# A change to a kernel

A Trainium2 kernel in Tile. Each change is traced through the code before it is run; then its result is given, and at the end why.

## The inputs

From the reference program:

~~~python
D_MODEL = 1024
BATCH = 1
SEQ = 512
DEPTH = 1
GRID_W = 64
CTX_LEN = 256
N_MIX_GROUPS = 4
D_GROUP = D_MODEL // N_MIX_GROUPS
D_MIX = N_MIX_GROUPS * D_GROUP
A_HEADS = 4
A_QK = 32
A_V = D_GROUP // A_HEADS
Q_BLOCK = 128
ROPE_BASE = 10000.0
B_HEADS = 4
B_DIM = D_GROUP // B_HEADS
WIN_R = 8
WIN_C = 16
POOL_SIZES = (2, 4, 8, 16)
POOL_CH = D_GROUP // len(POOL_SIZES)
HY_CH = D_GROUP
HY_ORDER = 2
HY_SHORT = 3
HY_BANDS = 16
HY_EMB = 1 + 2 * HY_BANDS
HY_HIDDEN = 64
HY_SIN_FREQ = 1.0
HY_MIN_DECAY = math.log(1e-2) / 1.5
HY_MAX_DECAY = math.log(1e-2) / 0.3
D_IN = 2 * A_HEADS * 2 * A_QK + A_HEADS * A_V + 3 * B_HEADS * B_DIM + D_GROUP + (HY_ORDER + 1) * HY_CH
N_EXPERTS = 16
N_EXPERT_GROUPS = 4
TOPK_GROUPS = 1
TOP_K = 2
D_EXPERT = 512
EPS = 1e-6
kernel_name = 'hybrid_diffusion_parallel_heads_moe'
F32 = jnp.float32
_drawn_inputs = setup_inputs
def setup_inputs(seed: int = 0) -> dict:
    key = jax.random.key(seed)
    ks = iter(jax.random.split(key, 40))
    def nrm(shape, s):
        return s * jax.random.normal(next(ks), shape, F32)
    return {
        'x': nrm((BATCH, SEQ, D_MODEL), 1.0),
        'c': nrm((BATCH, D_MODEL), 1.0),
        'ctx': nrm((BATCH, CTX_LEN, D_MODEL), 1.0),
        'c_ctx': nrm((D_MODEL,), 1.0),
        'norm1_g': 1.0 + nrm((DEPTH, D_MODEL), 0.1),
        'norm2_g': 1.0 + nrm((DEPTH, D_MODEL), 0.1),
        'ada_w': nrm((DEPTH, D_MODEL, 6 * D_MODEL), 0.5 * D_MODEL ** -0.5),
        'ada_b': nrm((DEPTH, 6 * D_MODEL), 0.02),
        'w_in': nrm((DEPTH, D_MODEL, D_IN), D_MODEL ** -0.5),
        'w_out': nrm((DEPTH, D_MIX, D_MODEL), D_MIX ** -0.5),
        'a_lambda': nrm((DEPTH, 4, A_QK), 0.1),
        'a_subln_g': 1.0 + nrm((DEPTH, A_V), 0.1),
        'b_rpb': nrm((DEPTH, B_HEADS, 2 * WIN_R - 1, 2 * WIN_C - 1), 0.1),
        'pool_w': nrm((DEPTH, len(POOL_SIZES), POOL_CH, POOL_CH), POOL_CH ** -0.5),
        'pool_scale': 1.0 + nrm((DEPTH, D_GROUP), 0.1),
        'hy_short_w': nrm((DEPTH, HY_SHORT, (HY_ORDER + 1) * HY_CH), 0.5),
        'hy_short_b': nrm((DEPTH, (HY_ORDER + 1) * HY_CH), 0.02),
        'hy_f_w1': nrm((DEPTH, HY_EMB, HY_HIDDEN), HY_EMB ** -0.5),
        'hy_f_b1': nrm((DEPTH, HY_HIDDEN), 0.1),
        'hy_f_w2': nrm((DEPTH, HY_HIDDEN, HY_HIDDEN), HY_HIDDEN ** -0.5),
        'hy_f_b2': nrm((DEPTH, HY_HIDDEN), 0.1),
        'hy_f_w3': nrm((DEPTH, HY_HIDDEN, HY_ORDER * 2 * HY_CH), HY_HIDDEN ** -0.5),
        'hy_f_b3': nrm((DEPTH, HY_ORDER * 2 * HY_CH), 0.1),
        'hy_skip': nrm((DEPTH, HY_ORDER, HY_CH), 0.5),
        'router_w': nrm((D_MODEL, N_EXPERTS), D_MODEL ** -0.5),
        'router_b': nrm((N_EXPERTS,), 0.01),
        'moe_w1': nrm((DEPTH, N_EXPERTS, D_MODEL, D_EXPERT), D_MODEL ** -0.5),
        'moe_w3': nrm((DEPTH, N_EXPERTS, D_MODEL, D_EXPERT), D_MODEL ** -0.5),
        'moe_w2': nrm((DEPTH, N_EXPERTS, D_EXPERT, D_MODEL), D_EXPERT ** -0.5),
        'final_g': 1.0 + nrm((D_MODEL,), 0.1),
    }
def setup_inputs(seed=0):
    import zlib
    import numpy as np
    out = dict(_drawn_inputs(seed))
    spreads = {}
    factors = {'a_lambda': 8.0, 'b_rpb': 32.416, 'a_subln_g': 3.203, 'pool_scale': 3.227}
    for name, (base, spread) in spreads.items():
        noise = np.random.default_rng([zlib.crc32(name.encode()), seed]).standard_normal(out[name].shape)
        drawn = base * np.exp(spread * noise) if base else spread * noise
        out[name] = jnp.asarray(drawn.astype(out[name].dtype))
    for name, factor in factors.items():
        out[name] = (out[name] * factor).astype(out[name].dtype)
    return out
~~~

## The kernel

This version passes the check below. Parts that the changes do not touch are left out, as marked.

~~~python
import math
from contextlib import ExitStack
import concourse.bass as bass
import concourse.tile as tile
from concourse import mybir
from concourse._compat import with_exitstack
F32 = mybir.dt.float32
F32R = mybir.dt.float32r
I32 = mybir.dt.int32
AF = mybir.ActivationFunctionType
ALU = mybir.AluOpType
AX = mybir.AxisListType
PSUM = bass.MemoryType.PSUM
DRAM = bass.MemoryType.DRAM
S = 512
CTX = 256
D = 1024
NE = 16
EPS = 1e-6
ND, ND_LO = 2, 2
NS = NE + ND
NX = 8
NSM = 8
BIG = 1.0e30
TWO_PI_INV = 1.0 / (2.0 * math.pi)
MAGIC = 12582912.0
PI_A = 6.28125
PI_B = 0.0019350051879882812
PI_C = 3.0199159819567e-07
PI_MAX = 3.1415925
C_ID, C_ROT, C_BONE, C_ONES, C_LT = 0, 128, 256, 384, 512
C_IOTA = 640
C_TOK = 768
C_BEF = 772
C_VAL = 788
C_KEY = 796
NC_A = 812
OOB = 1024.0
HALF = 0.49609375
W_WIN = (0, 8, 24, 32)
@with_exitstack
def tile_hybrid_block(ctx, tc, ins, out):
    nc = tc.nc
    V, A, G, T, SY = nc.vector, nc.scalar, nc.gpsimd, nc.tensor, nc.sync
    def open_pool(name, side=None, space=None):
        st = ExitStack()
        kw = {"space": space} if space is not None else {"reuse_waits": "tile"}
        if side is not None:
            kw["side"] = side
        return st.enter_context(tc.tile_pool(name=name, bufs=1, **kw)), st
    def classes(pool, *sizes):
        def get(shape, dt, name, bufs=None):
            n = 4 * math.prod(shape[1:])
            for size, cnt in sizes:
                if n <= size:
                    return pool.tile(shape, dt, tag=f"c{size}", name=name, bufs=cnt)
            raise ValueError(name)
        return get
    def f(ap):
        return ap.bitcast(F32)
    def split(hi, lo, src, eng=None):
        A.copy(hi, src)
        (eng or V).tensor_sub(lo, src, f(hi))
    def mm3(ps, a, b, start, stop):
        T.matmul(ps, a[0], b[0], start=start, stop=False)
        T.matmul(ps, a[0], b[1], start=False, stop=False)
        T.matmul(ps, a[1], b[0], start=False, stop=stop)
# ... lines 68 to 73 left out
    dr = ctx.enter_context(tc.tile_pool(name="dr", bufs=1, space=DRAM))
    NRAW, NWH = 2, 2
    class Weights:
        def __init__(self, srcs, ahead=2, tags=("raw",)):
            self.srcs, self.ahead, self.tags = srcs, ahead, tags
            self.raw, self.hi, self.n = {}, {}, 0
        def load(self, upto):
            for i in range(len(self.raw), min(upto, len(self.srcs))):
                tag = self.tags[i % len(self.tags)]
                pool = rawp if tag == "raw" else wsp
                t = pool.tile([128, 2048], F32, tag=tag, name="raw", bufs=2)
                SY.dma_start(t, self.srcs[i][0])
                self.raw[i] = t
        def split(self, upto):
            for i in range(len(self.hi), min(upto, len(self.srcs))):
                self.load(i + 1)
                if not self.srcs[i][1]:
                    self.hi[i] = None
                    continue
                hi = wsp.tile([128, 2048], F32R, tag="wh", name="wh", bufs=NWH)
                lo = wsp.tile([128, 2048], F32R, tag="wl", name="wl", bufs=NWH)
                if len(self.srcs[i]) > 2:
                    self.srcs[i][2](self.raw[i])
                split(hi, lo, self.raw[i], self.srcs[i][1])
                self.hi[i] = [hi, lo]
        def next(self):
            self.n += 1
            return self.get(self.n - 1)
        def get(self, i):
            self.load(i + 1 + self.ahead)
            self.split(i + 1)
            if self.hi[i] is None:
                return self.raw[i]
            return self.hi[i]
    def run(g):
        for _ in g:
            pass
    def weave_n(main, fill):
        for n in main:
            for _ in range(n):
                next(fill, None)
        run(fill)
    def weave_part(main, fill):
        for n in main:
            for _ in range(n):
                next(fill, None)
    def chain(*gs):
        for g in gs:
            yield from g
    ca = cst.tile([128, NC_A], F32, name="ca")
# ... lines 124 to 133 left out
    vec = cst.tile([128, ins["vec"].shape[1]], F32, name="vec")
# ... lines 135 to 140 left out
    cvec = cst.tile([128, 8, 2], F32, name="cvec")
    SY.dma_start(cvec, ins["cc"])
    w1s = cst.tile([33, 64], F32, name="w1s")
    G.dma_start(w1s, ins["hw1"])
    w2s = cst.tile([64, 66], F32, name="w2s")
    G.dma_start(w2s, ins["hw2"])
    epsb = cst.tile([128, 1], F32, name="epsb")
    V.memset(epsb, EPS)
    xd, cd = ins["x"], ins["ctx"]
    kspec = dr.tile([2, 2, 128, 4, 256], F32, name="kspec")
    qd = dr.tile([2, 256, 512], F32, name="qd")
    kd = dr.tile([2, 256, 768], F32, name="kd")
    bqd = dr.tile([128, 2, 512], F32, name="bqd")
    bkd = dr.tile([128, 2, 768], F32, name="bkd")
    bvd = dr.tile([768, 256], F32, name="bvd")
    avd = dr.tile([768, 256], F32, name="avd")
    mixd = dr.tile([4, 128, 2, 2, 512], F32, name="mixd")
    rowd = dr.tile([4, 1024], F32, name="rowd")
    xld = dr.tile([512, 1024], F32, name="xld")
    hld = dr.tile([512, 1024], F32, name="hld")
    psx, psx_s = open_pool("psx", None, PSUM)
    pst, pst_s = open_pool("pst", None, PSUM)
    def xbank(name, shape=(128, 512)):
        return psx.tile(list(shape), F32, tag="x", name=name, bufs=2)
    def jbank(name, shape=(128, 512)):
        return psx.tile(list(shape), F32, tag="j", name=name, bufs=2)
    def tbank(name, shape=(128, 512)):
        return pst.tile(list(shape), F32, tag="t", name=name, bufs=2)
# ... lines 169 to 171 left out
    hT = [[htp.tile([128, 4, 512], F32R, name=f"ht{q}{i}") for i in range(2)] for q in range(2)]
    hC = [htp.tile([128, 8, 256], F32R, name=f"hc{q}") for q in range(2)]
    dftp, dftp_s = open_pool("dftp", "left")
    t1, t1_s = open_pool("t1", "right")
    def rstd_of(dst, ssq, n):
        A.activation(dst, ssq, AF.Sqrt, scale=1.0 / n, bias=epsb)
        V.reciprocal(dst, dst)
    def load_x(src, nt):
        xs = []
        for j in range(nt):
            t = t1.tile([128, 1024], F32, tag="xin", name="xin", bufs=6)
            SY.dma_start(t, src[j * 128:(j + 1) * 128, :])
            xs.append(t)
        return xs
    def norm_x(xs):
        nt = len(xs)
        rs = t1.tile([128, nt], F32, name=f"rs{nt}")
        for j in range(nt):
            s1 = t1.tile([128, 1024], F32, tag="xsq", name="xsq", bufs=1)
            A.activation(s1, xs[j], AF.Square, accum_out=rs[:, j:j + 1])
        rstd_of(rs, rs, 1024.0)
        for j in range(nt):
            V.tensor_scalar_mul(xs[j], xs[j], rs[:, j:j + 1])
# ... lines 195 to 207 left out
    dftf = [[dftp.tile([128, 2, 4, 128], F32R, name=f"fwd{ft}{q}") for q in range(2)] for ft in range(2)]
    def sine(dst, p, bias):
        u = fw([64, 512], F32, "su")
        k = fw([64, 512], F32, "sk")
        V.tensor_scalar(u, p, bias, None, op0=ALU.add)
        V.tensor_scalar(k, u, TWO_PI_INV, MAGIC, op0=ALU.mult, op1=ALU.add)
        V.tensor_scalar(k, k, MAGIC, None, op0=ALU.subtract)
        V.scalar_tensor_tensor(u, k, -PI_A, u, op0=ALU.mult, op1=ALU.add)
        V.scalar_tensor_tensor(u, k, -PI_B, u, op0=ALU.mult, op1=ALU.add)
        V.scalar_tensor_tensor(u, k, -PI_C, u, op0=ALU.mult, op1=ALU.add)
        V.tensor_scalar(u, u, PI_MAX, -PI_MAX, op0=ALU.min, op1=ALU.max)
        A.activation(dst, u, AF.Sin)
# ... lines 220 to 284 left out
    sl = cst.tile([128, 8, 2], F32, name="sl")
    A.activation(sl, cvec, AF.Silu)
    pm = pst.tile([128, 32], F32, name="pm")
    md = cst.tile([128, 16, 2], F32, name="md")
    m1 = cst.tile([128, 8, 2], F32, name="m1")
    def ada1():
        for c in range(8):
# ... lines 292 to 295 left out
            r = t1.tile([2, 256], F32, tag="adr", name="adr", bufs=1)
# ... lines 297 to 305 left out
    def modulate(xs, vi):
        nt = len(xs)
        n = nt * 128
        for k in range(8):
# ... lines 310 to 312 left out
            hf = t1.tile([128, 512], F32, tag="hf", name="hf", bufs=2)
# ... lines 314 to 333 left out
    def sbank(name, shape=(128, 512)):
        return pss.tile(list(shape), F32, tag="t", name=name, bufs=4)
    def ada_acc(get, i):
        acc = get([128, 1024], F32, "acc") if get else htp.tile([128, 1024], F32, tag="acc", name="acc", bufs=1)
        G.memset(acc, 0.0)
        SY.dma_start(acc[0:1, :], ins["adab2"][i:i + 1, :])
        return acc
    def ada_step(t, acc, c):
        for k in range(2):
            V.scalar_tensor_tensor(acc, t[:, k * 1024:(k + 1) * 1024], sl[:, c * 2 + k, 0:1], acc, op0=ALU.mult,
                                   op1=ALU.add)
    mcol = cst.tile([128, 2, 8], F32, name="mcol")
    def ada_fin(i, acc):
        for q in range(2):
            p = jbank("mr", (1, 512))
            T.matmul(p, ones[:, 0:1], acc[:, q * 512:(q + 1) * 512], start=True, stop=True)
            V.tensor_copy(acc[0:1, q * 512:(q + 1) * 512], p)
        A.dma_start(rowd[i:i + 1, :], acc[0:1, :])
        if i in (1, 2):
            p = jbank("rcol", (128, 8))
            for k in range(8):
                T.transpose(p[:, k:k + 1], acc[0:1, k * 128:(k + 1) * 128], ident[0:1, 0:1])
            V.tensor_copy(mcol[:, i - 1], p)
    GS = (7, 8, 1, 0, 2, 4, 6, 5, 3)
    ADA_N = {8: 2, 1: 2, 0: 2, 2: 2, 4: 2, 6: 2, 5: 2, 3: 2}
    ada_seq = [(i, c) for i in range(4) for c in range(4)]
    ada_at = {}
    srcs, at = [(ins["w_in"][GS[0]], G)], {GS[0]: 0}
# ... lines 362 to 371 left out
        at[i, c] = len(srcs)
        srcs.append((ins["ada2"][i, c], None))
    at["wo"] = len(srcs)
    def gate_w(half):
        def go(t):
            t = t.rearrange("p (k n) -> p k n", k=4)
            g = gb["g1"][:, None, half * 512:(half + 1) * 512].to_broadcast([128, 4, 512])
            V.tensor_tensor(t, t, g, op=ALU.mult)
        return go
# ... lines 381 to 385 left out
    def flush():
        while fins:
            ada_fin(*fins.pop())
    def mid(g, get):
        k = GS.index(g) + 1
        flush()
        if k < len(GS):
            W2.split(at[GS[k]] + 1)
        for i, c in ada_at[g]:
            if c == 0:
                flush()
                acc_of[i] = ada_acc(None, i)
            ada_step(W2.get(at[i, c]), acc_of[i], c)
            if c == 3:
                fins.append((i, acc_of[i]))
    def proj_w(g):
        w = W1.next() if g == 9 else W2.get(at[g])
        return [t.rearrange("p (k n) -> p k n", k=8) for t in w]
    def proj_T(g, with_ctx, use, get=None):
# ... lines 405 to 440 left out
    def put_mix(get, kt_, src):
        if kt_ // 2 in mixt:
            m = mixt[kt_ // 2]
            split(m[:, 0, kt_ % 2], m[:, 1, kt_ % 2], src)
            return
        put.append(kt_)
        t = get([128, 2, 512], F32R, "mx")
        split(t[:, 0], t[:, 1], src)
        (SY if kt_ > 5 else G).dma_start(mixd[kt_ // 2, :, :, kt_ % 2, :], f(t[:]))
    hp_, hp_s = open_pool("hp", "left")
    hw = classes(hp_, (2048, 3), (4096, 3), (8192, 3))
    x1T = hp_.tile([128, 4, 256], F32, name="x1T")
    x2c = hp_.tile([128, 2, 512], F32, name="x2c")
    dfti = [[hp_.tile([128, 2, 2, 256], F32R, name=f"inv{par}{q}") for q in range(2)] for par in range(2)]
# ... lines 455 to 457 left out
    def short_conv(u, g, m, pl):
        hb = pw([128, 512], F32, "hb")
        A.copy(hb.rearrange("p (r c) -> p c r", r=8), pl.rearrange("p (c r) -> p c r", r=8))
        ct = g * 2 + m
        A.activation(u, hb, AF.Identity, scale=shw[:, 6 + ct:7 + ct], bias=shb[:, ct:ct + 1])
        V.scalar_tensor_tensor(u[:, 1:512], hb[:, 0:511], shw[:, ct:ct + 1], u[:, 1:512], op0=ALU.mult, op1=ALU.add)
        V.scalar_tensor_tensor(u[:, 0:511], hb[:, 1:512], shw[:, 12 + ct:13 + ct], u[:, 0:511], op0=ALU.mult,
                               op1=ALU.add)
    def tr_time(u):
        p = sbank("ut")
        uu = u.rearrange("p (s q) -> p s q", q=2)
        for j in range(4):
            T.transpose(p[:, j * 128:(j + 1) * 128], uu[:, (j % 2) * 128:(j % 2) * 128 + 128, j // 2], ident)
        return p.rearrange("p (j c) -> p j c", j=4)
    def use_v(m, pl, pc):
        u = pw([128, 512], F32, "hu")
        short_conv(u, 2, m, pl)
        p = tr_time(u)
        split(vt[:, 0, :, m * 128:(m + 1) * 128], vt[:, 1, :, m * 128:(m + 1) * 128], p)
    def use_x1(m, pl, pc):
        u = pw([128, 512], F32, "hu")
        short_conv(u, 0, m, pl)
        p = tr_time(u)
        A.copy(x1T[:, :, m * 128:(m + 1) * 128], p)
    def use_x2(m, pl, pc):
        short_conv(x2c[:, m, :], 1, m, pl)
    W2.load(1)
    run(proj_T(9, False, use_v))
    for par in range(2):
        for q in range(2):
            G.dma_start(dfti[par][q], ins["dfti"][:, par, q])
    def spectra(n, src, ys, n0, n1):
        for ft in range(2):
            fwd = dftf[ft]
            K = hw([128, 4, 256], F32, "kt")
# ... lines 493 to 527 left out
            split(y[:, 0], y[:, 1], t)
            ys.append(y)
            if ft == 1:
                yield n1 - n1 // 2
    def hyconv():
# ... lines 533 to 535 left out
        for par in range(2):
            p = xbank("pz")
            gi = dfti[par]
            for st in range(2):
                for ft in range(2):
                    for cs in range(2):
                        mm3(p[:, st * 256:(st + 1) * 256],
                            [gi[q][:, ft, cs, st * 128:(st + 1) * 128] for q in range(2)],
                            [ys[ft][:, q, par * 2 + cs, :] for q in range(2)],
                            ft == 0 and cs == 0, ft == 1 and cs == 1)
            z = hw([128, 2, 256], F32, "zz")
            V.tensor_mul(z, p.rearrange("p (s c) -> p s c", s=2), x1T[:, par * 2:par * 2 + 2, :])
# ... lines 548 to 551 left out
        for m in range(2):
            p = xbank("py")
            for par in range(2):
                for ft in range(2):
                    for cs in range(2):
                        mm3(p[:, par * 256:(par + 1) * 256],
                            [ys[ft][:, q, par * 2 + cs, m * 128:(m + 1) * 128] for q in range(2)],
                            [dfti[par][q][:, ft, cs, :] for q in range(2)],
                            ft == 0 and cs == 0, ft == 1 and cs == 1)
            o = hw([128, 512], F32, "mo")
            for par in range(2):
# ... lines 563 to 567 left out
    lp = cst.tile([128, 2, 32], F32, name="lp")
    lr = cst.tile([128, 4], F32, name="lr")
# ... lines 570 to 576 left out
    def use_aqk(dst, rope, scale=1.0):
        def use(m, pl, pc):
# ... lines 579 to 581 left out
            T.matmul(p, rotp, q, start=True, stop=True)
            t = pw([128, 512], F32, "at")
            V.tensor_mul(t, p, rope[:, 1, :])
            G.tensor_mul(q, q, rope[:, 0, :])
# ... lines 586 to 595 left out
    def put_v(dst, get):
        def use(j, p):
            t = get([128, 256], F32, "bvs")
            (A.copy if j % 2 else V.tensor_copy)(t, p)
            SY.dma_start(dst[j * 128:(j + 1) * 128, :], t)
        return use
    def projA():
        rope = pw([128, 2, 512], F32, "rope")
        G.dma_start(rope, ins["rope"])
        yield from proj_T(7, False, use_x1, pw)
        yield from proj_T(8, False, use_x2, pw)
        yield from proj_T(1, True, use_aqk(kd, rope), pw)
        yield from proj_T(0, False, use_aqk(qd, rope, -(32 ** -0.5)), pw)
        yield from proj_N(2, put_v(avd, pw), pw)
    weave_n(hyconv(), projA())
# ... lines 611 to 617 left out
    gb["g1"] = rb_.tile([128, 1024], F32, tag="gb", name="g1b", bufs=1)
# ... lines 619 to 623 left out
    LAG = 2
    def attnA():
        avs = aw([128, 6, 256], F32, "av")
        SY.dma_start(avs, avd.rearrange("(j p) c -> p j c", p=128))
        tiles = [(h, qt) for h in range(4) for qt in range(4)]
        qk, ss, st = {}, {}, {}
        def load(h):
            qs = aw([96, 2, 512], F32R, "qst")
            ks = aw([96, 2, 768], F32R, "kst")
            for cmp in range(2):
                r0 = h * 64 + cmp * 32
                for i, (qi, ki) in enumerate(((0, 0), (1, 0), (0, 1))):
                    SY.dma_start(f(qs[i * 32:(i + 1) * 32, cmp, :]), qd[qi, r0:r0 + 32, :])
                    SY.dma_start(f(ks[i * 32:(i + 1) * 32, cmp, :]), kd[ki, r0:r0 + 32, :])
            qk[h] = (qs, ks)
        def scores(h, qt, cmp):
            qs, ks = qk[h]
            s = pss.tile([128, 1024], F32, tag="s", name="s", bufs=2)
            q = qs[:, cmp, qt * 128:(qt + 1) * 128]
            T.matmul(s[:, 0:512], q, ks[:, cmp, 0:512], start=True, stop=True)
            T.matmul(s[:, 512:768], q, ks[:, cmp, 512:768], start=True, stop=True)
            ss[h, qt, cmp] = s
        def av(h, qp, aT):
            po = xbank("poA", (128, 256))
            for c in range(6):
                T.matmul(po, avs[:, c, (h // 2) * 128:(h // 2 + 1) * 128], aT[:, c, :], start=(c == 0), stop=(c == 5))
            rr = slice((h % 2) * 64, (h % 2) * 64 + 64)
            A.copy(st["os"][rr, qp * 256:(qp + 1) * 256], po[rr, :])
        def soft(ti, h, qt):
            if qt == 0 and h + 1 < 4:
                load(h + 1)
            ml = cst.tile([128, 4], F32, tag="ml", name="ml", bufs=6)
            e = aw([128, 2, 768], F32, "eA")
            for cmp in range(2):
                s = ss.pop((h, qt, cmp))
                V.tensor_reduce(ml[:, cmp:cmp + 1], s[:, 0:768], axis=AX.X, op=ALU.min)
                A.activation(e[:, cmp, :], s[:, 0:768], AF.Exp, scale=-1.0, bias=ml[:, cmp:cmp + 1],
                             accum_out=ml[:, 2 + cmp:3 + cmp])
                if ti + 1 < 16:
                    scores(*tiles[ti + 1], cmp)
            l = ml[:, 2:4]
            V.reciprocal(l, l)
# ... lines 666 to 672 left out
        def outp(h, qt):
            a = prob.pop((h, qt))
            qq = qt % 2
            if qt == 0 and h % 2 == 0:
                st["os"] = aw([128, 512], F32, "oA")
            if qq == 0:
# ... lines 679 to 690 left out
            if qq == 1:
                yield 1
                av(h, qt // 2, aT)
            if qt == 3 and h % 2 == 1:
                os_ = st["os"]
                o2 = aw([128, 512], F32, "oA2")
# ... lines 697 to 709 left out
        scores(0, 0, 1)
        for ti, (h, qt) in enumerate(tiles):
            yield from soft(ti, h, qt)
            if ti >= LAG:
                yield from outp(*tiles[ti - LAG])
        for ti in range(16 - LAG, 16):
            yield from outp(*tiles[ti])
    near = {}
    def spill_b(m, shape, name, dst):
        if m == 0:
            near[name] = rb_.tile(shape, F32R, tag="rb", name=name + "0", bufs=NRB)
            return near[name], lambda: None
        t = pw(shape, F32R, name)
        return t, lambda: A.dma_start(dst, f(t[:]))
    def use_bk(m, pl, pc):
        t, put = spill_b(m, [128, 2, 768], "bk", bkd)
        split(t[:, 0, :512], t[:, 1, :512], pl)
        split(t[:, 0, 512:], t[:, 1, 512:], pc)
        put()
    def use_bq(m, pl, pc):
        q = pw([128, 512], F32, "bq")
        A.activation(q, pl, AF.Copy, scale=-0.125)
        t, put = spill_b(m, [128, 2, 512], "bq", bqd)
        split(t[:, 0], t[:, 1], q)
        put()
    icn = pw_.tile([128, 2, 512], F32, name="icn")
    G.dma_start(icn, ins["icnt"])
    pwt = cst.tile([128, 2, 128], F32, name="pwt")
    G.dma_start(pwt, ins["poolw"])
    late = []
    def use_pool(m, pl, pc):
        PAD = 8
# ... lines 742 to 760 left out
        def fin():
            p = jbank("pp")
            T.matmul(p, pwt[:, m, :], sm, start=True, stop=True)
            o = pw([128, 512], F32, "po")
            A.activation(o.rearrange("p (c r) -> p r c", r=8), p.rearrange("p (r c) -> p r c", r=8), AF.Copy,
                         scale=psc[:, m:m + 1])
            put_mix(pw, 4 + m, o)
        late.append(fin)
    a2 = lambda i: [(ins["ada2"][i, c], None) for c in range(4)]
    ad = a2(0) + a2(1) + a2(2) + a2(3)
    wo = [(ins["w_out"][half * 2 + kh], G) for kh in (1, 0) for half in range(2)]
    pin = lambda g: [(ins["w_in"][g], G)]
    def projB():
        yield from proj_T(4, True, use_bk, pw)
        yield from proj_T(6, False, use_pool, pw)
        for i, _ in enumerate(proj_N(5, put_v(bvd, pw), pw)):
            if i in (2, 3):
                late.pop(0)()
            yield
        yield from proj_T(3, False, use_bq, pw)
        flush()
        W2.n = at["wo"]
    R0, RK = 0, 1
    LQ, LT = 1, 2
    NET, NEB = 2, 5
    def attnB():
# ... lines 787 to 791 left out
        for g in range(2):
            mixt[g] = rel["r2"].tile([128, 2, 2, 512], F32R, tag="r2", name=f"mix{g}", bufs=NR2)
# ... lines 794 to 797 left out
        def bw(shape, dt, name, n):
            return bp_.tile(shape, dt, tag=name, name=name, bufs=n)
# ... lines 800 to 803 left out
        o1 = bw([128, 512], F32, "oB", 2)
        tiles = [(h, qt) for h in range(4) for qt in range(4)]
        ld, sB, st = {}, {}, {}
        def load(hp):
            if hp == 0:
                bk, bq = near["bk"], near["bq"]
            else:
                bq, bk = far
                SY.dma_start(f(bk[:]), bkd)
                SY.dma_start(f(bq[:]), bqd)
            bv, bvx = bvs[hp]
            cs_ = slice(hp * 128, hp * 128 + 128)
            SY.dma_start(bv, bvd[:, cs_].rearrange("(j p) c -> p j c", p=128))
            SY.dma_start(bvx, bvd[64:448, cs_].rearrange("(j p) c -> p j c", p=128))
            ld[hp] = (bq, bk, bv, bvx)
        def load_bias(h):
            bias = b1[h] if h < 2 else bw([128, 4, 256], F32, "bias", 2)
            SY.dma_start(bias, ins["bias"][h])
            ld["b", h] = bias
        def scores(h, qt):
            bq, bk, _, _ = ld[h // 2]
            rr = slice((h % 2) * 64, (h % 2) * 64 + 64)
            p = jbank("sB")
            w0 = W_WIN[qt] * 8
            for (o0, k0) in ((0, w0), (256, 512)):
                mm3(p[:, o0:o0 + 256], [bq[rr, q, qt * 128:(qt + 1) * 128] for q in range(2)],
                    [bk[rr, q, k0:k0 + 256] for q in range(2)], True, True)
            sB[h, qt] = p
# ... lines 832 to 835 left out
        for ti, (h, qt) in enumerate(tiles):
            if qt == LQ and h + 1 < 4:
                load_bias(h + 1)
            if ti == LT:
                load(1)
            if qt == 0 and h % 2 == 0:
                st["os"] = o1 if h == 0 else bw([128, 512], F32, "oB", 2)
            _, _, bv, bvx = ld[h // 2]
# ... lines 844 to 846 left out
            ml = cst.tile([128, 4], F32, tag="ml", name="ml", bufs=6)
            V.tensor_sub(e[:, :256], p[:, :256], bias[:, qt, :])
            A.copy(e[:, 256:], p[:, 256:])
            V.tensor_reduce(ml[:, 0:1], e, axis=AX.X, op=ALU.min)
            A.activation(e, e, AF.Exp, scale=-1.0, bias=ml[:, 0:1], accum_out=ml[:, 1:2])
            V.reciprocal(ml[:, 1:2], ml[:, 1:2])
            A.activation(e, e, AF.Copy, scale=ml[:, 1:2])
            yield 1
            if ti + 2 < 16:
                scores(*tiles[ti + 2])
            yield 1
            if rest and ti >= R0 and ti % RK == 0:
                i, c = rest.pop(0)
                if c == 0:
                    acc_of[i] = ada_acc(lambda s, d, n: bw(s, d, n, 1), i)
                ada_step(W2.get(at[i, c]), acc_of[i], c)
                if not rest:
                    fins.append((i, acc_of[i]))
            qq = qt % 2
            if qq == 0:
# ... lines 867 to 873 left out
            if qq == 1:
# ... lines 875 to 877 left out
                for i in range(2):
                    T.matmul(po, bv[:, 4 + i, :], eT[:, 2 + i, :], start=(i == 0), stop=False)
                for q2 in range(2):
                    qt_ = qp * 2 + q2
                    for i in range(2):
                        vv_ = bv[:, (0 if qt_ == 0 else 2) + i, :] if qt_ in (0, 3) else bvx[:, qt_ - 1 + i, :]
                        T.matmul(po[:, q2 * 128:(q2 + 1) * 128], vv_, eT[:, i, q2 * 128:(q2 + 1) * 128], start=False,
                                 stop=(q2 == 1 and i == 1))
                rr = slice((h % 2) * 64, (h % 2) * 64 + 64)
                A.copy(st["os"][rr, qp * 256:(qp + 1) * 256], po[rr, :])
            if qt == 3 and h % 2 == 1:
                put_mix(None, 2 + h // 2, st["os"])
        flush()
    def load_mix(pool, g):
        mixt[g] = pool.tile([128, 2, 2, 512], F32R, name=f"mix{g}")
        SY.dma_start(f(mixt[g][:]), mixd[g])
# ... lines 894 to 896 left out
    RATE = 0.8
    acc_ = 0.0
    for n in attnA():
        acc_ += n * RATE
        while acc_ >= 1:
            acc_ -= 1
            next(fillB, None)
# ... lines 904 to 909 left out
    xl = [wd_.tile([128, 1024], F32, name=f"xl{j}") for j in range(4)]
    rw = wd_.tile([128, 8, 16], F32, name="rw")
    n2b = wd_.tile([128, 1024], F32, name="n2b")
    def wo_unit(w, half, j, kh, ks):
        p = psb.tile([128, 512], F32, tag="w", name="pw", bufs=4)
        for k in ks:
            mt = mixt[kh * 2 + k // 2]
            mm3(p, [mt[:, q, k % 2, j * 128:(j + 1) * 128] for q in range(2)],
                [w[q].rearrange("p (k n) -> p k n", k=4)[:, k, :] for q in range(2)], k == ks[0], k == ks[-1])
        xv = xl[j][:, half * 512:(half + 1) * 512]
        V.tensor_add(xv, p, xv)
    w2 = []
    def wout1():
# ... lines 923 to 936 left out
        for half in range(2):
            w2.append(W2.next())
            for j in range(4):
                wo_unit(w2[half], half, j, 0, (0, 1, 2))
                yield
    wo_ = wout1()
    for _ in range(3):
        next(wo_)
    for i, _ in enumerate(fillB):
        if i >= RB0 and i % RBK == 0:
            next(wo_, None)
    run(wo_)
# ... lines 949 to 954 left out
    def brow(i, name):
        t = we([128, 1024], F32, name)
        SY.dma_start(t, rowd[i].partition_broadcast(128))
        return t
    lg = rt_.tile([128, 4, 16], F32, name="lg")
    rs2 = rt_.tile([128, 4], F32, name="rs2")
# ... lines 961 to 965 left out
    b16 = rt_.tile([128, 16], F32, name="b16")
# ... lines 967 to 969 left out
    rw2 = rt_.tile([128, 8, 16], F32, name="rw2")
# ... lines 971 to 974 left out
    def rlogit(j, half):
        p = xbank("tH")
        for i in range(4):
            k = half * 4 + i
            T.transpose(p[:, i * 128:(i + 1) * 128], xl[j][:, k * 128:(k + 1) * 128], ident)
        ht = we([128, 4, 128], F32, "htr")
        A.copy(ht, p.rearrange("p (c q) -> p c q", q=128))
        if half == 0:
            plT[j] = jbank("plT", (16, 128))
        for i in range(4):
            k = half * 4 + i
            T.matmul(plT[j], rw2[:, k, :], ht[:, i, :], start=(k == 0), stop=(k == 7))
# ... lines 987 to 1004 left out
    units = [(j, half) for j in range(4) for half in range(2)]
    for n, (j, half) in enumerate(units):
        wo_unit(w2[half], half, j, 0, (3,))
        if n > 0:
# ... lines 1009 to 1013 left out
    exw = rt_.tile([128, 1], F32, name="exw")
# ... lines 1015 to 1020 left out
    MB = {"ohp": ("x", 4), "xTs": ("x", 4), "xT0": ("x", 4), "xT1": ("x", 4), "ysb": ("y", 2), "hsum": ("hsum", 1),
          "hs": ("hs", 2), "hxs": ("hx", 2), "hx0": ("hx", 2), "hx1": ("hx", 2)}
    def mp(shape, dt, name):
        tag, n = MB[name]
        return mo_.tile(shape, dt, tag=tag, name=name, bufs=n)
    def small(shape, name, dt=F32):
        return rs_.tile(shape, dt, name=name)
# ... lines 1028 to 1030 left out
    mx = small([128, 4, 1], "r_mx")
    V.tensor_reduce(mx, lg, axis=AX.X, op=ALU.max)
    sco = small([128, 4, 16], "r_sc")
    V.tensor_tensor(sco, lg, mx.to_broadcast([128, 4, 16]), op=ALU.subtract)
# ... lines 1035 to 1045 left out
    gs = small([128, 4, 4], "r_gs")
    V.tensor_reduce(fl(gs), pr, axis=AX.X, op=ALU.max)
    def ranks(dst, src, n, nm):
        t = small([128, n, 4, 2, 4], "rk" + nm)
        o = src[:, :, None, :].to_broadcast([128, n, 4, 4])
        m = src[:, :, :, None].to_broadcast([128, n, 4, 4])
        V.tensor_tensor(t[:, :, :, 0, :], o, m, op=ALU.is_equal)
        V.tensor_tensor(t[:, :, :, 1, :], o, m, op=ALU.is_gt)
        V.tensor_tensor(t[:, :, :, 0, :], t[:, :, :, 0, :], bef[:, None].to_broadcast([128, n, 4, 4]), op=ALU.mult)
        V.tensor_reduce(dst, t.rearrange("p n m a b -> p (n m) (a b)"), axis=AX.X, op=ALU.add)
# ... lines 1056 to 1065 left out
    M = small([128, 4, 16], "r_M")
# ... lines 1067 to 1114 left out
    def spread(ohp, q_, r_, msk, k4, nt):
        V.tensor_tensor(ohp[:, k4], iota[:, None, :].to_broadcast([128, 4, 128]),
                        r_[:, k4, None].to_broadcast([128, 4, 128]), op=ALU.is_equal)
        V.tensor_tensor(msk[:, k4], iota[:, None, 0:nt].to_broadcast([128, 4, nt]),
                        q_[:, k4, None].to_broadcast([128, 4, nt]), op=ALU.is_equal)
    def lookup(p, ohp, oht, msk, val, k4):
        nt, nv = msk.shape[2], val.shape[2]
        V.tensor_tensor(oht[:, k4], msk[:, k4, None, :].to_broadcast([128, 4, nv, nt]),
                        val[:, k4, :, None].to_broadcast([128, 4, nv, nt]), op=ALU.mult)
        for i in range(k4.start, k4.stop):
            T.matmul(fl(p), ohp[:, i, :], oht[:, i].rearrange("p a b -> p (a b)"), start=(i == 0), stop=(i == 7))
    vid = ca[:, C_VAL:C_VAL + 8].rearrange("p (a b) -> p a b", b=1)
    rget = lambda shape, dt, name: small(shape, name, dt)
    q_, r_ = place(rget, tb, ALU.is_gt)
    ohp = mp([128, 8, 128], F32R, "ohp")
    oht = [mo_.tile([128, 8, i + 1, NS], F32R, name=f"oht{i}") for i in range(2)]
    msk = mo_.tile([128, 8, NS], F32, name="msk")
# ... lines 1132 to 1138 left out
    NXG = 2
    order = [0, 1, 8, 9, 2, 10, 3, 11, 4, 12, 5, 13, 6, 14, 7, 15]
    tiles = []
    for s in order:
        for q in range(2 if ND_LO <= s < ND_LO + ND else 1):
            col = s + q + (s > ND_LO) + (s > ND_LO + 1)
            tiles.append((s, q, s >= NE - NSM or (s == ND_LO + 1 and q == 1), col))
    rows_of = lambda k: 64 if tiles[k][2] else 128
    xgs = [mo_.tile([128, 1024], F32, name=f"xg{i}") for i in range(NXG)]
    for t in xgs:
        G.memset(t, 0.0)
    tab = {"ids": ids}
    def gather(xg, tix, rows=128):
        G.indirect_dma_start(out=xg[0:rows], out_offset=None, in_=hld[:, :],
                             in_offset=bass.IndirectOffsetOnAxis(ap=tab["ids"][0:rows, 0, tix:tix + 1], axis=0),
                             bounds_check=511, oob_is_err=False)
    for i in range(NXG):
        gather(xgs[i], tiles[i][3], rows_of(i))
    gate = small([128, 2, 4], "r_gate")
    tt = small([128, 2, 4, 16], "r_tt")
# ... lines 1159 to 1204 left out
    def ring_tile(name):
        pool, tag, n = ring[rot[0] % len(ring)]
        rot[0] += 1
        return pool.tile([128, 2048], F32, tag=tag, name=name, bufs=n)
    mw = ins["moe_w"]
    mwr = mw.rearrange("e c p n -> (e c p) n")
    g2b = rb_.tile([128, 1024], F32, tag="gb", name="g2b", bufs=1)
    SY.dma_start(g2b, rowd[3].partition_broadcast(128))
    def x_prep(xg, get, small=False):
        if small:
            xT = get([128, 8, 2, 64], F32R, "xTs")
        else:
            xT = [get([128, 8, 128], F32R, f"xT{q}") for q in range(2)]
        r = 64 if small else 128
        for g in range(2):
            p = psm.tile([128, 4, r], F32, tag="tp", name="tpx", bufs=2)
            for i in range(4):
                k = g * 4 + i
                T.transpose(p[:, i, :], xg[0:r, k * 128:(k + 1) * 128], ident[0:r, 0:r])
            k4 = slice(g * 4, g * 4 + 4)
            if small:
                split(xT[:, k4, 0, :], xT[:, k4, 1, :], p)
            else:
                split(xT[0][:, k4, :], xT[1][:, k4, :], p)
        if small:
            return xT.rearrange("p k a b -> p k (a b)")
        return xT
    def mm(st, ps, x, k, w, start, stop):
        if st["small"]:
            T.matmul(ps, x[:, k, :], w[0], start=start, stop=False)
            T.matmul(ps, x[:, k, :], w[1], start=False, stop=stop)
        else:
            mm3(ps, [t[:, k, :] for t in x], w, start, stop)
    def up(st, c, w):
        if c == 0:
            st["ph"] = psm.tile([128, 2, 512], F32, tag="h", name="h", bufs=2)
        wv = [t_.rearrange("p (k n) -> p k n", k=4) for t_ in w]
        for i in range(4):
            k = (c // 2) * 4 + i
            mm(st, st["ph"][:, c % 2, :], st["xT"], k, [v[:, i, :] for v in wv], k == 0, k == 7)
    def act(st, tix, get):
        ph = st["ph"]
        r = 128
        if st["small"]:
            r = 64
            sb = get([64, 2, 512], F32, "hsum")
            A.copy(sb, ph[64:128])
            V.tensor_add(sb, ph[0:64], sb)
            ph = sb
        hs = get([r, 512], F32, "hs")
        A.activation(hs, ph[:, 0], AF.Silu)
        V.scalar_tensor_tensor(hs, hs, tab["gsl"][0:r, tix:tix + 1], ph[:, 1], op0=ALU.mult, op1=ALU.mult)
        st["hs"] = hs
    def act_t(st, get):
        r = 64 if st["small"] else 128
        p = psm.tile([128, 4, r], F32, tag="tp", name="tph", bufs=2)
        for i in range(4):
            T.transpose(p[:, i, :], st["hs"][:, i * 128:(i + 1) * 128], ident[0:r, 0:r])
        if st["small"]:
            hx = get([128, 4, 2, 64], F32R, "hxs")
            split(hx[:, :, 0, :], hx[:, :, 1, :], p)
            st["hx"] = hx.rearrange("p k a b -> p k (a b)")
        else:
            st["hx"] = [get([128, 4, 128], F32R, f"hx{q}") for q in range(2)]
            split(st["hx"][0], st["hx"][1], p)
    def down(st, c, w):
        if c == 4:
            st["py"] = psm.tile([128, 2, 512], F32, tag="y", name="y", bufs=1)
        wv = [t_.rearrange("p (k n) -> p k n", k=2) for t_ in w]
        for i in range(2):
            fk = (c - 4) * 2 + i
            for n in range(2):
                mm(st, st["py"][:, n, :], st["hx"], fk, [v[:, i, n * 512:(n + 1) * 512] for v in wv], fk == 0, fk == 3)
    def finish(st, tix, get, parts=1):
        r = 64 if st["small"] else 128
        ysb = get([r, 1024], F32, "ysb")
        py = st["py"]
        pf = py.rearrange("p a b -> p (a b)")
        w = 1024 // parts
        for n in range(parts):
            cs_ = slice(n * w, n * w + w)
            if st["small"]:
                A.copy(ysb[:, cs_], pf[64:128, cs_])
                V.tensor_add(ysb[:, cs_], pf[0:64, cs_], ysb[:, cs_])
                V.tensor_mul(ysb[:, cs_], ysb[:, cs_], g2b[0:64, cs_])
            else:
                V.tensor_mul(ysb[:, cs_], pf[:, cs_], g2b[:, cs_])
        G.indirect_dma_start(out=xld[:, :],
                             out_offset=bass.IndirectOffsetOnAxis(ap=tab["ids"][0:r, 0, tix:tix + 1], axis=0),
                             in_=ysb, in_offset=None, bounds_check=511, oob_is_err=False, compute_op=ALU.add)
    NW = 4
    AHEAD = 3
    WC = 1280
    def w_moe(i):
        i %= NW
        pool, x, n = (wsp, "", NWH) if i < NWH else (rc_, "2", NW - NWH)
        return [pool.tile([128, 2048], F32R, tag=q + x, name=q, bufs=n) for q in ("wh", "wl")]
    of = lambda s: [t for t, x in enumerate(tiles) if x[0] == s]
    ups = lambda s: [(t, c + d) for c in (0, 2) for t in of(s) for d in range(2)]
    downs = lambda s: [(t, c) for t in of(s) for c in (4, 5)]
    steps = ups(order[0])
    for n, s in enumerate(order):
        if n + 1 < NE:
            steps += ups(order[n + 1])
        steps += downs(s)
    first = [steps.index((t, 0)) for t in range(len(tiles))]
    chunks = []
    last_use = {}
    for i, (t, c) in enumerate(steps):
        k = (tiles[t][0], c)
        if k not in chunks:
            chunks.append(k)
        last_use[k] = i
    eids = {}
    wq = {}
    def load_w(t, s, c):
        if s < 2:
            SY.dma_start(t, mw[s, c])
            return
        if s not in eids:
            eids[s] = SY.value_load(eosi[0:1, s:s + 1], min_val=0, max_val=NE - 1)
        SY.dma_start(t, mw[bass.ds(eids[s], 1), c].rearrange("e p n -> p (e n)"))
    loads = [k for k in chunks if k[0] < 2] + [k for k in chunks if k[0] > 1]
    raws = {}
    def ensure(m):
        n = len(wq)
        while n <= m:
            k = chunks[n]
            while k not in raws:
                kl = loads[len(raws)]
                raws[kl] = ring_tile("mw")
                load_w(raws[kl], *kl)
            t, w = raws[k], w_moe(n)
            A.copy(w[0], t)
            wc = 0 if n < NW else WC
            for eng, cs_ in ((V, slice(0, wc)), (G, slice(wc, 2048))):
                if cs_.start < cs_.stop:
                    eng.tensor_sub(w[1][:, cs_], t[:, cs_], f(w[0][:, cs_]))
            wq[k] = w
            n += 1
    sts = [{"small": t[2]} for t in tiles]
    prepped = [0]
    def prep_next():
        k = prepped[0]
        if k < len(tiles):
            sts[k]["xT"] = x_prep(xgs[k % NXG], mp, tiles[k][2])
            if k + NXG < len(tiles):
                gather(xgs[k % NXG], tiles[k + NXG][3], rows_of(k + NXG))
            prepped[0] += 1
    cidx = {k: i for i, k in enumerate(chunks)}
    for i, (t, c) in enumerate(steps):
        k = (tiles[t][0], c)
        m = cidx[k]
        ensure(m)
        for d in range(1, 2):
            if m + d < len(chunks) and (m + d < NW or last_use[chunks[m + d - NW]] < i):
                ensure(m + d)
        st = sts[t]
        while prepped[0] < len(tiles) and first[prepped[0]] <= i + AHEAD:
            prep_next()
        if c < 4:
            up(st, c, wq[k])
        else:
            if c == 4:
                act_t(st, mp)
            down(st, c, wq[k])
        if c == 3:
            act(st, tiles[t][3], mp)
        if c == 5:
            finish(st, tiles[t][3], mp, 2 if t == len(tiles) - 1 else 1)
    rc_s.close()
    mo_s.close()
    rx_s.close()
    r2_s.close()
    fi_, fi_s = open_pool("fin", "right")
    fg = fi_.tile([128, 1024], F32, name="fgb")
    SY.dma_start(fg, ins["fg"].partition_broadcast(128))
    nxv = nc.values_load(nxi[0:1, 0:1], min_val=0, max_val=NX)
    with tc.If(nxv > 0):
        ov_, ov_s = open_pool("over", "left")
        ow = lambda shape, dt, name: ov_.tile(shape, dt, tag=name, name=name, bufs=1)
        xe = ow([128, NX], F32, "xe")
        xc = ow([128, 16], F32, "xc")
        for i in range(NX):
            V.tensor_scalar(xc, xi, float(i) + 0.5, None, op0=ALU.is_lt)
# ... lines 1390 to 1405 left out
        for nm, val in (("i", vid), ("g", vg)):
            o_ = ow([128, 8, val.shape[2], NX], F32R, "ox" + nm)
            p = psm.tile([128, val.shape[2], NX], F32, tag="tp", name="px" + nm, bufs=2)
            for k4 in halves:
                if nm == "i":
                    spread(ohx, q_, r_, mskx, k4, NX)
                lookup(p, ohx, o_, mskx, val, k4)
            px.append(p)
        tab["ids"] = ow([128, 1, NX], I32, "idx")
        V.tensor_scalar(tab["ids"], px[0], OOB, None, op0=ALU.add)
# ... lines 1416 to 1422 left out
        for i in range(NX):
            st = {"small": False}
            gather(xo, i)
            st["xT"] = x_prep(xo, ow)
            for c in range(6):
                t = ow([128, 2048], F32, "owr")
                G.indirect_dma_start(out=t, out_offset=None, in_=mwr,
                                     in_offset=bass.IndirectOffsetOnAxis(ap=wix[:, i, c:c + 1], axis=0))
                w = [ow([128, 2048], F32R, q) for q in ("owh", "owl")]
                split(w[0], w[1], t)
                if c == 4:
                    act(st, i, ow)
                    act_t(st, ow)
                (up if c < 4 else down)(st, c, w)
            finish(st, i, ow)
        ov_s.close()
    wrm = cst.tile([128, 1], F32, name="wrm")
    A.activation(wrm, epsb, AF.Sqrt)
    xvs = []
    for j in range(4):
        xvs.append(fi_.tile([128, 1024], F32, name=f"xvf{j}"))
        SY.dma_start(xvs[j], xld[j * 128:(j + 1) * 128, :])
    for j in range(4):
        xv = xvs[j]
        r = cst.tile([128, 1], F32, tag="xr", name="xr", bufs=4)
        o = fi_.tile([128, 1024], F32, tag="o", name="o", bufs=4)
        A.activation(o, xv, AF.Square, accum_out=r)
        rstd_of(r, r, 1024.0)
        for n in range(2):
            cs_ = slice(n * 512, n * 512 + 512)
            V.scalar_tensor_tensor(o[:, cs_], xv[:, cs_], r, fg[:, cs_], op0=ALU.mult, op1=ALU.mult)
# ... lines 1454 to 1458 left out
def _consts():
# ... lines 1460 to 1517 left out
    for w in (2, 4, 8, 16):
        cnt.append(np.clip(ti + w // 2, 0, S) - np.clip(ti - w // 2, 0, S))
    ic = (f32(1.0) / np.stack(cnt, 0).astype(f32)).astype(f32)
    c["icnt"] = np.ascontiguousarray(ic.repeat(64, axis=0).reshape(2, 128, S).transpose(1, 0, 2))
    return c
def _layout(inp):
# ... lines 1524 to 1538 left out
    vec[:, 50] = np.tile(g["a_subln_g"][0], 2)
# ... lines 1540 to 1583 left out
def kernel(**inputs):
    import numpy as _np
    import concourse.bacc as _bacc
    import concourse.tile as _tile
    from concourse import mybir as _mybir
    from concourse.bass_utils import run_bass_kernel_spmd as _run
    nc = _bacc.Bacc("TRN2", target_bir_lowering=False, num_devices=1)
    data = _layout(inputs)
    arrays, aps = {}, {}
    for name, a in data.items():
        arrays[f"in_{name}_dram"] = a
        aps[name] = nc.dram_tensor(f"in_{name}_dram", a.shape, _mybir.dt.from_np(a.dtype), kind="ExternalInput").ap()
    o = nc.dram_tensor("out_0_dram", (S, D), _mybir.dt.from_np(_np.dtype("float32")), kind="ExternalOutput").ap()
    with _tile.TileContext(nc, schedule_with_timeline_sim=True) as tc:
        tile_hybrid_block(tc, aps, o)
    r = _run(nc, [arrays], core_ids=[0])
# ... lines 1600 to 1602 left out
~~~

## The check

Each version is built for the chip and then run in the instruction-level simulator with its race detector on. The run must end, and the outputs must be finite and agree with the reference within bounds. A version can fail by a data race, a semaphore race, a deadlock, NaN or inf, wrong values, a read of memory that it has not written, or a refusal by the build. The simulator fills memory that was never written with NaN and refuses most reads of bytes that still belong to an earlier tile. Tile gives a tile its slot at its first write; tiles of one tag take their slots in the order in which the code first writes them, while other ready work may be reordered; a deadlock over slots is found when the kernel is built.

## Change 1, to the kernel above

~~~diff
--- before.py
+++ after.py
@@ -1289,9 +1289,12 @@
                 V.tensor_mul(ysb[:, cs_], ysb[:, cs_], g2b[0:64, cs_])
             else:
                 V.tensor_mul(ysb[:, cs_], pf[:, cs_], g2b[:, cs_])
+        st["ysb"] = ysb
+    def scatter(st, tix):
+        r = 64 if st["small"] else 128
         G.indirect_dma_start(out=xld[:, :],
                              out_offset=bass.IndirectOffsetOnAxis(ap=tab["ids"][0:r, 0, tix:tix + 1], axis=0),
-                             in_=ysb, in_offset=None, bounds_check=511, oob_is_err=False, compute_op=ALU.add)
+                             in_=st["ysb"], in_offset=None, bounds_check=511, oob_is_err=False, compute_op=ALU.add)
     NW = 4
     AHEAD = 3
     WC = 1280
@@ -1343,35 +1346,44 @@
             wq[k] = w
             n += 1
     sts = [{"small": t[2]} for t in tiles]
-    prepped = [0]
-    def prep_next():
-        k = prepped[0]
-        if k < len(tiles):
-            sts[k]["xT"] = x_prep(xgs[k % NXG], mp, tiles[k][2])
-            if k + NXG < len(tiles):
-                gather(xgs[k % NXG], tiles[k + NXG][3], rows_of(k + NXG))
-            prepped[0] += 1
     cidx = {k: i for i, k in enumerate(chunks)}
-    for i, (t, c) in enumerate(steps):
+    todo = {}
+    def at(i, fn, *args):
+        todo.setdefault(i, []).append((fn, args))
+    LOOK, D_ACT, D_TR, D_FIN, D_SC, D_PREP, D_GA = 2, 0, 1, 0, 1, 4, 1
+    last_up = {t: i for i, (t, c) in enumerate(steps) if c == 3}
+    last_dn = {t: i for i, (t, c) in enumerate(steps) if c == 5}
+    first_dn = {t: i for i, (t, c) in enumerate(steps) if c == 4}
+    def prep(k):
+        sts[k]["xT"] = x_prep(xgs[k % NXG], mp, tiles[k][2])
+    def fetch(k):
+        gather(xgs[k % NXG], tiles[k][3], rows_of(k))
+    for t in range(len(tiles)):
+        at(max(first[t] - D_PREP, 0) - 0.5, prep, t)
+        if t + NXG < len(tiles):
+            at(max(first[t] - D_PREP, 0) - 0.5 + D_GA, fetch, t + NXG)
+        at(last_up[t] + D_ACT + 0.2, act, sts[t], tiles[t][3], mp)
+        at(min(last_up[t] + D_TR + 0.3, first_dn[t] - 0.4), act_t, sts[t], mp)
+        at(last_dn[t] + D_FIN + 0.4, finish, sts[t], tiles[t][3], mp, 2 if t == len(tiles) - 1 else 1)
+        at(last_dn[t] + D_SC + 0.5, scatter, sts[t], tiles[t][3])
+    def look(i):
+        m = cidx[tiles[steps[i][0]][0], steps[i][1]]
+        for d in range(1, LOOK + 1):
+            if m + d < len(chunks) and (m + d < NW or last_use[chunks[m + d - NW]] <= i):
+                ensure(m + d)
+    def step(i):
+        t, c = steps[i]
         k = (tiles[t][0], c)
-        m = cidx[k]
-        ensure(m)
-        for d in range(1, 2):
-            if m + d < len(chunks) and (m + d < NW or last_use[chunks[m + d - NW]] < i):
-                ensure(m + d)
-        st = sts[t]
-        while prepped[0] < len(tiles) and first[prepped[0]] <= i + AHEAD:
-            prep_next()
-        if c < 4:
-            up(st, c, wq[k])
-        else:
-            if c == 4:
-                act_t(st, mp)
-            down(st, c, wq[k])
-        if c == 3:
-            act(st, tiles[t][3], mp)
-        if c == 5:
-            finish(st, tiles[t][3], mp, 2 if t == len(tiles) - 1 else 1)
+        ensure(cidx[k])
+        (up if c < 4 else down)(sts[t], c, wq[k])
+    for i in range(len(steps)):
+        at(i, step, i)
+        at(i + 0.6, look, i)
+    ET = mybir.EngineType
+    with tc.manual_schedule(engines={ET.DVE, ET.Activation, ET.Pool, ET.PE}):
+        for i in sorted(todo):
+            for fn, args in todo[i]:
+                fn(*args)
     rc_s.close()
     mo_s.close()
     rx_s.close()
@@ -1435,6 +1447,7 @@
                     act_t(st, ow)
                 (up if c < 4 else down)(st, c, w)
             finish(st, i, ow)
+            scatter(st, i)
         ov_s.close()
     wrm = cst.tile([128, 1], F32, name="wrm")
     A.activation(wrm, epsb, AF.Sqrt)
~~~

### Trace

1. The diff, hunk by hunk.
- `finish` loses its scatter and stores `st["ysb"]`. A new `scatter(st, tix)` issues the same accumulating DMA from `ysb` (tag "y", 2 slots) into `xld`.
- The step loop becomes a table `todo` of calls keyed by time, replayed in sorted order. It moves `x_prep` (tag "x", 4 slots; PSUM "tp", 2), `gather` (xgs, 2 tiles), `act` (tag "hs", 2; "hsum", 1), `act_t` (tag "hx", 2; "tp"), `finish`, `scatter` and the weight look-ahead `ensure` (NW = 4 pairs).
- The replay sits in `tc.manual_schedule(engines={DVE, Activation, Pool, PE})`. As its name and argument say, those four engines take the instructions in the order written. SP is not in the set.
- The overflow block calls `scatter(st, i)` after `finish`.

2. Names. `def at` rebinds the dict `at` that `proj_w`, `mid` and `attnB` index as `at[g]` or `at[i, c]`. Do any such reads remain after the rebinding? The generators that use them are drained by `weave_n(hyconv(), projA())` and `fillB` much earlier, and the overflow block uses none. In the overflow block `st` gets "ysb" from `finish` before `scatter` reads it. No name is missing.

3. Tiles by hand. With `order = [0, 1, 8, 9, 2, 10, 3, 11, ...]`, experts 2 and 3 have two tiles each. The list is t0 = expert 0, t1 = 1, t2 = 8 (small), t3 = 9 (small), t4 = (2,0) big, t5 = (2,1) big, because only `s == ND_LO + 1 and q == 1` makes a second tile small. Then t6 = 10 (small), t7 = (3,0) big, t8 = (3,1) small.

Steps: t0 up 0-3, t1 up 4-7, t0 down 8-9, t2 up 10-13, t1 down 14-15, t3 up 16-19, t2 down 20-21. The ups of expert 2 take 22-29: (4,0) 22, (4,1) 23, (5,0) 24, (5,1) 25, (4,2) 26, (4,3) 27, (5,2) 28, (5,3) 29. Then t3 down 30-31, t6 up 32-35, t4 down 36-37, t5 down 38-39.

4. Tag "x", 4 slots, a big tile taking 2. Prep times: t0 and t1 at -0.5 (4 slots); t2 at 5.5, t0 done at 3; t3 at 11.5; t4 at 17.5, with t3 holding one slot, making 3; t5 at 19.5, after t3's last up at 19, making 4. t6 at 27.5 follows t4's last up at 27. Every needed slot is freed earlier in PE order, so the extra lead does no harm.

5. Gathers. `fetch(t + NXG)` runs one unit after `prep(t)`: t2 at 0.5 against its prep at 5.5, t4 at 6.5 against 17.5, t6 at 18.5 against 27.5. The overwrite of `xgs[k % NXG]` follows the transposes that read it, an order Tile tracks. This closes.

6. Tag "hx": `"hxs": ("hx", 2), "hx0": ("hx", 2), "hx1": ("hx", 2)`, so 2 slots. A big tile takes both, a small one takes one, and they are held until that tile's `down` with c = 5. Previously `act_t` ran at c == 4, just before the tile's own first down, when the earlier tile's downs were over. Now it runs at `min(last_up[t] + D_TR + 0.3, first_dn[t] - 0.4)`.
- t0: 4.3, both slots, held to step 9.
- t1: 8.3, before step 9. ACT's copy into hx0 stalls until PE does step 9. Can PE get there? Chunk 9, expert 0's c = 5, was ensured by `look(7)` at 7.6, since m + 2 = 9 and chunk 5's last use is 5 <= 7. Its ACT copy therefore precedes the stalled one. PE runs step 9 and the stall ends.
- t2: 14.3, waits for step 15 (t1). `look(13)` has ensured chunks 14 and 15, so this also resolves.
- t3: 20.3, one slot. t2 holds the other to 21, so there is no stall.

7. Then t4: last up 27, act at 27.2, `act_t` at min(28.3, 35.6) = 28.3. t3 still holds one hx slot until step 31. The ACT copy writes hx0 into the one free slot. The DVE half of `split`, `(eng or V).tensor_sub(lo, src, f(hi))`, first writes hx1 and needs t3's slot, released only by PE's step 31. DVE therefore stops at 28.3.

8. Can PE reach step 31? The PE order after 28.3 is step 29 (5,3), step 30 (t3, c = 4), `act_t(t5)` at min(30.3, 37.6) = 30.3, step 31. The transposes at 30.3 read `st["hs"]` of t5. Its last writer is `V.scalar_tensor_tensor(hs, hs, ...)` in `act(t5)` at 29.2, behind the stopped `tensor_sub` in the DVE order. PE waits for DVE at 30.3, and DVE waits for PE's step 31. The cycle closes with nothing outside it to break it.

9. Does the cycle depend on which slot goes to which tile? Suppose t4 did get both slots. t5's `act_t` at 30.3 then needs two more, and t4 frees its own only at step 37. ACT stops at t5's hx0 copy. Steps 32-36 use chunks 28-32, for expert 10 and then (2,4). At step 29, m = 25, so `look(29)` at 29.6 reaches at most chunk 27. Chunk 28's `A.copy(w[0], t)` therefore comes after 30.3 in ACT order. PE cannot pass step 32, step 37 is never reached, and ACT never moves. Two live big tiles need four hx slots and the tag has two, so the demand fails on any assignment.

10. Would reordering save it? Tile may move other ready work, but the engines concerned are all among those listed in `manual_schedule`. The loads on SP are outside the cycle and release no hx slot.

11. The rest, briefly. "y" in PSUM has one slot. `finish` at `last_dn + 0.4` reads it before the next c == 4 step, so it is free in time. The "y" tag of `ysb` has 2 slots, and `scatter` comes one step after `finish`. For t4 that is 38.5 and for t5 40.5, so at most two are live. The "h" tag has 2 slots: t4 at 22 follows act(t3) at 19.2, t5 at 24 takes the other, and t6 at 32 follows act(t4) at 27.2. Weights: chunk m + 2 requires the displaced chunk's `last_use <= i`, and the look at i + 0.6 comes after step i, so its readers are already issued. None of these fails.

12. Weighing. Only the "hx" tag fails. The cycle of step 8 lies on the fixed program order, with constants that are all printed, and step 9 shows a second one behind it for the other slot assignment. It depends on no timing and is met at build, when slots are assigned. The residual doubt is whether `manual_schedule` really holds the written order on each listed engine. The forecast is a deadlock over the hx slots around t4 and t5.

Verdict before the run: it deadlocks (chance of passing: 5 in 100).

### Result

The version deadlocked.

~~~text
DeadlockException: Deadlock detected!
Tile hx1_4710 (needed by I-4712, InstTensorTensor from kernel.py::63) is waiting for a slot of tag 'hx' of pool 'moe' (bufs=2); all of that tag's slots are held by hx0_4709, hxs_4528.
Tile mw_5014 (needed by I-5015, InstDMACopy from kernel.py::1329) is waiting for a slot of tag 'r2' of pool 'r2' (bufs=4); all of that tag's slots are held by mw_4749, mw_4894, mw_4939, mw_4995.
If the tiles on a line above must be live at the same time, raise bufs= for their tag or give some of them another tag.
  line 1610, in kernel: with _tile.TileContext(nc, schedule_with_timeline_sim=True) as tc:
~~~

## Trying a fix

Steps 7 and 8 found it: hx1_4710 is t4's low half, hx0_4709 its high half and hxs_4528 t3's tile. The mw_5014 line is likely the same stall. `act_t` must follow the previous tile's last down, yet t4's should precede t6's `act`, since tag "hs" also has two slots.

~~~diff
--- before.py
+++ after.py
@@ -1364,5 +1364,5 @@
             at(max(first[t] - D_PREP, 0) - 0.5 + D_GA, fetch, t + NXG)
         at(last_up[t] + D_ACT + 0.2, act, sts[t], tiles[t][3], mp)
-        at(min(last_up[t] + D_TR + 0.3, first_dn[t] - 0.4), act_t, sts[t], mp)
+        at(min(max(last_up[t] + D_TR, last_dn.get(t - 1, 0)) + 0.3, first_dn[t] - 0.4), act_t, sts[t], mp)
         at(last_dn[t] + D_FIN + 0.4, finish, sts[t], tiles[t][3], mp, 2 if t == len(tiles) - 1 else 1)
         at(last_dn[t] + D_SC + 0.5, scatter, sts[t], tiles[t][3])
~~~

t4's `act_t` moves to 31.3, after t3's down at 31, and t5's to 37.3, after t4's at 37; every hx slot is then released by an earlier written step. The hs slot of t4 is free before `act` of t6 at 35.2, so placing `act_t` this early avoids a second cycle with the prep at 35.5. No space is added. What remains is the left-out ring of weight tiles and the untried fixed order. Chance of passing: 84 in 100.

The patched version passed the check.

The run confirms that the build now finds an order and that the check passes; the patched version was not run on a chip. The patch cures the fault and keeps part of the early `act_t`: t4's stands at 31.3, its first down at 36, but t5's moves from 30.3 to 37.3, just before its first down at 38. "`act_t` must follow the previous tile's last down" is too wide. t3 had a free slot at 20.3 and t1's stall ended by itself, yet both lose one step of lead. The cycle with the prep was not run alone.

## Why change 1 failed

Under a fixed order on each engine, a tile's first write may wait for a slot only if the last use of that slot by its holder, read or write, can be reached without passing the waiting write, directly or through another engine. The two slots come from the `("hx", 2)` entries in `MB`, and the wait comes from the message. The failing version timed `act_t` by the tile's own steps alone. Before change 1 it was called at `c == 4`, after every earlier tile's downs, and no fixed order was asked for.

On a chip. The build stops while the instructions are being ordered, so no program exists and nothing reaches a chip.

The trace in hindsight. The forecast of a deadlock was right. Steps 7 and 8 decided it, and they hold. The last sentence of step 9 argues from the slot count alone. That count would also condemn t0 and t1, which overlap at 8.3 and whose stall step 6 rightly shows ending; for t4 and t5 it is the order of the instructions that closes the cycle. The other slot assignment that steps 9 and 12 suppose cannot arise in the written order: t3 takes its slot at 20.3 and keeps it until step 31, so t4 cannot hold both at 28.3. Step 9's second cycle, with t5 asking for both slots before t4's down at 37, was not run on its own; the patched version removes it by moving t5 to 37.3. The result fits the reading of `manual_schedule` in step 1, which was taken from its name and argument, and so speaks against the doubt in step 12.

To carry over. When a change moves a tile's first write earlier under a fixed per-engine order, list for each slot of its tag the previous holder's last use, read or write, and check that for at least one of them no engine must pass the stalled write, directly or through another engine, before reaching that use. Count the tiles that take two slots separately from those that take one. When a repair moves the write later again, check the tags that the moved call releases as well.
